# Two-layer hybrid model: delta-rule, retention and state-space mixers with MLPs

A Trainium2 kernel in Tile, and a series of changes to it. Each change is traced through the code, then its result is given.

The kernel keeps the activations in SBUF as two float32r parts, `xh` and `xl`, and each projection runs three matmuls per block (`mm3`) into PSUM tiles of tag `g`, with the weights split in the same way by `load_w`. Layer 0 runs delta-rule heads and retention pairs, layer 1 runs four state-space groups, and each mixer leaves its long-sequence result in DRAM `spill` tiles and its eight decode columns in `dmix`. `out_proj` then accumulates into `self.acc`, and `mlp` alternates `up` blocks with `down` blocks that add into the same tiles. The row statistics are summed in `ssq` and turned into `rstd_bc` by `rstd_from`. No semaphores are written by hand: order comes from the tracked reads and writes of tiles and from the slots of each tag, which are 3, 3 and 2 PSUM banks for `g`, `m` and `s`.

## The inputs

The reference program's inputs, by name, type and shape:

~~~text
x_prompt: float32 [1, 1024, 1024]
x_sample: float32 [8, 1, 1024]
state_gdn: float32 [1, 8, 4, 128, 128]
state_gdn_conv: float32 [1, 8, 3, 1536]
state_ret: float32 [1, 8, 4, 64, 128]
state_ssm: float32 [1, 8, 32, 128, 64]
state_ssm_conv: float32 [1, 8, 3, 3072]
norm_mix: float32 [2, 1024]
norm_mlp: float32 [2, 1024]
norm_final: float32 [1024]
w_in_hyb: float32 [1, 1024, 3592]
gdn_conv_w: float32 [1, 4, 1536]
gdn_a_log: float32 [1, 4]
gdn_dt_bias: float32 [1, 4]
gdn_norm_w: float32 [1, 128]
ret_norm_w: float32 [1, 512]
w_out_hyb: float32 [1, 1024, 1024]
w_in_ssm: float32 [1, 1024, 5152]
ssm_conv_w: float32 [1, 4, 3072]
ssm_conv_b: float32 [1, 3072]
ssm_dt_bias: float32 [1, 32]
ssm_a_log: float32 [1, 32]
ssm_d: float32 [1, 32]
ssm_norm_w: float32 [1, 2048]
w_out_ssm: float32 [1, 2048, 1024]
mlp_w1: float32 [2, 1024, 4096]
mlp_w2: float32 [2, 4096, 1024]
~~~

## The kernel

This version passes the check below. Parts that the changes do not touch are left out, as marked.

~~~python
import math
from contextlib import ExitStack
import numpy as np
import concourse.bass as bass
import concourse.tile as tile
from concourse import mybir
F32 = mybir.dt.float32
F32R = mybir.dt.float32r
BF16 = mybir.dt.bfloat16
AF = mybir.ActivationFunctionType
ALU = mybir.AluOpType
AX = mybir.AxisListType
PSUM = bass.MemoryType.PSUM
P = 128
T = 1032
SEQ = 1024
NDEC = 8
NW = 344
NSL = [slice(i * NW, (i + 1) * NW) for i in range(3)]
KT = 8
CH = 128
NCH = SEQ // CH
EPS = 1e-6
HID = 32
PAST = 8192
_VEC = {}
# ... lines 27 to 32 left out
NVEC = _off
HYB_ORDER = []
def _gdn_cols(h):
    return [h * 128, 512 + h * 128, 1024 + h * 128, 1536 + h * 128]
def _ret_cols(t):
    return ([2056 + t * 128, 2312 + t * 128] + [2568 + (2 * t + j) * 128 for j in range(2)]
            + [3080 + (2 * t + j) * 128 for j in range(2)])
for _c in (_gdn_cols(0), _gdn_cols(1), _ret_cols(0), _gdn_cols(2), _gdn_cols(3), _ret_cols(1)):
    HYB_ORDER += _c
OUT_ORDER = [0, 1, 4, 5, 2, 3, 6, 7]
MASK_STEPS = [2, 4, 8, 16, 32, 64]
HF = 15
SHF = 7
RC = {}
# ... lines 47 to 51 left out
RC_N = _off
class Kern:
    def __init__(self, ctx, tc, I, O):
        self.ctx, self.tc, self.nc, self.I, self.O = ctx, tc, tc.nc, I, O
        nc = self.nc
        self.cp = ctx.enter_context(tc.tile_pool(name="cp", bufs=1))
        self.wp = ctx.enter_context(tc.tile_pool(name="wp", bufs=1))
        self.xp = ctx.enter_context(tc.tile_pool(name="xp", bufs=1))
        self.pp = ctx.enter_context(tc.tile_pool(name="pp", bufs=1, space=PSUM))
        c0 = self.cp.tile([P, 516], F32, name="c0")
# ... lines 62 to 67 left out
        self.vec = self.cp.tile([P, NVEC], F32, name="vec")
        nc.sync.dma_start(self.vec, I["vec"])
        self.rstd_bc = self.cp.tile([P, T], F32, name="rstd_bc")
        self.xh = [self.xp.tile([P, T], F32R, name=f"xh{k}") for k in range(KT)]
        self.xl = [self.xp.tile([P, T], F32R, name=f"xl{k}") for k in range(KT)]
    def V(self, name, i=0, n=1):
        a = _VEC[name][0] + i
        return self.vec[:, a:a + n]
    def pg(self, n=NW):
        return self.pp.tile([P, 512], F32, tag="g", name="pg", bufs=3)
    def pm(self):
        return self.pp.tile([P, 512], F32, tag="m", name="pm", bufs=3)
    def load_w(self, src, n, normw=None, lo_eng=None):
        nc = self.nc
        raw = self.wp.tile([P, 512], F32, tag="raw", name="raw", bufs=3)
        nc.sync.dma_start(raw[:, :n], src)
        if normw is not None:
            r3 = raw[:, :n].rearrange("p (k c) -> p k c", k=4)
            nc.gpsimd.tensor_tensor(out=r3, in0=r3, in1=normw.unsqueeze(2).to_broadcast([P, 4, n // 4]), op=ALU.mult)
        hi = self.wp.tile([P, 512], F32R, tag="hl", name="whi", bufs=6)
        lo = self.wp.tile([P, 512], F32R, tag="hl", name="wlo", bufs=6)
        nc.scalar.copy(hi[:, :n], raw[:, :n])
        (lo_eng or nc.vector).tensor_tensor(out=lo[:, :n], in0=raw[:, :n], in1=hi[:, :n].bitcast(F32), op=ALU.subtract)
        return hi, lo
    def mm3(self, ps, whi, wlo, xhi, xlo, start, stop):
        t = self.nc.tensor
        t.matmul(ps, lhsT=whi, rhs=xhi, start=start, stop=False)
        t.matmul(ps, lhsT=whi, rhs=xlo, start=False, stop=False)
        t.matmul(ps, lhsT=wlo, rhs=xhi, start=False, stop=stop)
    def gemm_tile(self, src, M, normw, evict):
        pss = [self.pg() for n in range(3)]
        for kh in range(2):
            hi, lo = self.load_w(src[:, kh * 4 * M:(kh + 1) * 4 * M], 4 * M, None if normw is None else normw[:, kh * 4:kh * 4 + 4])
            for n in range(3):
                for k4 in range(4):
                    k = kh * 4 + k4
                    s = slice(k4 * M, (k4 + 1) * M)
                    self.mm3(pss[n][:M, :NW], hi[:, s], lo[:, s], self.xh[k][:, NSL[n]], self.xl[k][:, NSL[n]],
                             k == 0, k == KT - 1)
        for n in range(3):
            evict(n, pss[n][:M, :NW])
    def gemm_flush(self, src, ah, al, evict):
        for m in range(8):
            hi, lo = self.load_w(src[m], 512, None, self.nc.gpsimd)
            for n in range(3):
                ps = self.pg()
                for k in range(4):
                    s = slice(k * 128, k * 128 + 128)
                    self.mm3(ps[:, :NW], hi[:, s], lo[:, s], ah[k][:, NSL[n]], al[k][:, NSL[n]], k == 0, k == 3)
                evict(m, n, ps[:, :NW])
    def split_piece(self, m, n, src, ssq, tp):
        nc = self.nc
        s = NSL[n]
        nc.scalar.copy(self.xh[m][:, s], src)
        nc.vector.tensor_tensor(out=self.xl[m][:, s], in0=src, in1=self.xh[m][:, s].bitcast(F32), op=ALU.subtract)
        self.square_piece(m, n, src, ssq, tp)
    def square_piece(self, m, n, src, ssq, tp):
        nc = self.nc
        s = NSL[n]
        if m == 0:
            nc.scalar.activation(ssq[:, s], src, AF.Square)
        else:
            sq = tp.tile([P, NW], F32, tag="sq", name="sq", bufs=2)
            nc.scalar.activation(sq, src, AF.Square)
            nc.gpsimd.tensor_tensor(out=ssq[:, s], in0=ssq[:, s], in1=sq, op=ALU.add)
    def rsqrt(self, out, src, tp, name):
        n = out.shape[0]
        v = self.mhalf[:n]
        sh = list(out.shape)
        while len(v.shape) < len(sh):
            v = v.unsqueeze(2)
        self.nc.gpsimd.tensor_tensor(out=out, in0=src, in1=v.to_broadcast(sh), op=ALU.pow)
    def rstd_from(self, ssq, tp):
        nc = self.nc
        ps = self.pm()
        pv = ps[:, 0:504].rearrange("p (c k) -> p c k", c=9)
        for c in range(9):
            w = 128 if c < 8 else 8
            nc.tensor.matmul(pv[:w, c, :], lhsT=ssq[:, c * 128:c * 128 + w], rhs=self.ones[:, :56], start=True, stop=True)
        ms = tp.tile([P, 9], F32, tag="ms", name="ms", bufs=1)
        rs = tp.tile([P, 9], F32, tag="rs", name="rs", bufs=1)
        for sl, w in ((slice(0, 8), 128), (slice(8, 9), 8)):
            nc.vector.tensor_scalar(out=ms[:w, sl], in0=pv[:w, sl, 0], scalar1=1.0 / 1024, scalar2=EPS, op0=ALU.mult, op1=ALU.add)
            self.rsqrt(rs[:w, sl], ms[:w, sl], tp, "rs")
        for half in range(2):
            pb = self.pm()
            for j in range(4):
                c = half * 4 + j
                nc.tensor.matmul(pb[:, j * 128:(j + 1) * 128], lhsT=rs[:, c:c + 1].to_broadcast([P, P]), rhs=self.ident, start=True, stop=True)
            nc.scalar.copy(self.rstd_bc[:, half * 512:half * 512 + 512], pb)
        pb = self.pm()
        nc.tensor.matmul(pb[:, 0:8], lhsT=rs[:8, 8:9].to_broadcast([8, P]), rhs=self.ident[:8, :8], start=True, stop=True)
        nc.scalar.copy(self.rstd_bc[:, 1024:1032], pb[:, 0:8])
    def load_x(self):
        nc, tc = self.nc, self.tc
        with tc.tile_pool(name="lx", bufs=1) as tp:
            ssq = tp.tile([P, T], F32, name="ssq0")
            for m in range(KT):
                xr = tp.tile([P, T], F32, tag="xr", name="xr", bufs=4)
                nc.sync.dma_start(xr, self.I["xT"][:, m, :])
                for n in range(3):
                    self.split_piece(m, n, xr[:, NSL[n]], ssq, tp)
            self.rstd_from(ssq, tp)
    def softplus(self, out, x, tp, tag, bufs=None):
        nc = self.nc
        sh = list(x.shape)
        def t(n):
            return tp.tile(sh, F32, tag=tag if bufs else tag + n, name="sp" + n, bufs=bufs or 1)
# ... lines 176 to 188 left out
    def conv_silu(self, out, xc, st, wcol, bcol, tp):
        nc = self.nc
        c = out
        pr = c[:, 0:SEQ]
        de = c[:, SEQ:T]
        if bcol is None:
            nc.scalar.activation(pr, xc[:, 0:SEQ], AF.Copy, scale=wcol(0))
            nc.vector.tensor_scalar(out=de, in0=xc[:, 3 + SEQ:3 + T], scalar1=wcol(3), scalar2=None, op0=ALU.mult)
        else:
            nc.scalar.activation(pr, xc[:, 0:SEQ], AF.Identity, scale=wcol(0), bias=bcol)
            nc.vector.tensor_scalar(out=de, in0=xc[:, 3 + SEQ:3 + T], scalar1=wcol(3), scalar2=bcol, op0=ALU.mult, op1=ALU.add)
        for i in (1, 2, 3):
            nc.vector.scalar_tensor_tensor(out=pr, in0=xc[:, i:i + SEQ], scalar=wcol(i), in1=pr, op0=ALU.mult, op1=ALU.add)
        for i in range(3):
            nc.vector.scalar_tensor_tensor(out=de, in0=st[:, i, :], scalar=wcol(i), in1=de, op0=ALU.mult, op1=ALU.add)
        self.silu2(c, 1.0, tp)
    def silu2(self, x, scale, tp):
        for s in (slice(0, 516), slice(516, T)):
            th = tp.tile([P, 516], F32, tag="th", name="th", bufs=1)
            self.nc.scalar.activation(th, x[:, s], AF.Tanh, scale=scale)
            self.nc.vector.scalar_tensor_tensor(out=x[:, s], in0=th, scalar=1.0, in1=x[:, s], op0=ALU.add, op1=ALU.mult)
    def layer(self, l):
        tc = self.tc
        nk = 16 if l else 8
        with ExitStack() as es:
            dp = es.enter_context(tc.tile_pool(name=f"spill{l}", bufs=1, space=bass.MemoryType.DRAM))
            self.spill = [dp.tile([P, SEQ], F32, name=f"spill{l}_{k}") for k in range(nk)]
            op = es.enter_context(tc.tile_pool(name=f"dec{l}", bufs=1))
            self.dmix = op.tile([P, nk, NDEC], F32, name=f"dmix{l}")
            with tc.tile_pool(name=f"mix{l}", bufs=1, reuse_waits="tile") as gp:
                (self.ssm_mixers if l else self.hyb_mixers)(gp)
            ap = es.enter_context(tc.tile_pool(name=f"acc{l}", bufs=1, reuse_waits="tile"))
            self.acc = [ap.tile([P, T], F32, name=f"acc{l}_{m}") for m in range(KT)]
            if l:
                self.out_proj("wos", 4, list(range(16)))
            else:
                self.out_proj("woh", 2, OUT_ORDER)
            self.mlp(l, self.acc, l == 1)
    def load_mixed(self, k, tp, dec):
        nc = self.nc
        raw = tp.tile([P, T], F32, tag="mraw", name="mraw", bufs=2)
        nc.sync.dma_start(raw[:, 0:SEQ], self.spill[k])
        nc.gpsimd.tensor_scalar(out=raw[:, SEQ:T], in0=dec, scalar1=1.0, scalar2=None, op0=ALU.mult)
        hi = tp.tile([P, T], F32R, tag="mhl", name="mhi", bufs=16)
        lo = tp.tile([P, T], F32R, tag="mhl", name="mlo", bufs=16)
        nc.scalar.copy(hi, raw)
        nc.vector.tensor_tensor(out=lo, in0=raw, in1=hi.bitcast(F32), op=ALU.subtract)
        return hi, lo
    def hyb_mixers(self, gp):
# ... lines 238 to 240 left out
        wi = iter(range(28))
        def proj(dst, off=0):
            normw = self.V("mix0", 0, 8)
            def ev(n, ps):
                nc.vector.tensor_tensor(out=dst[:, off + n * NW:off + (n + 1) * NW], in0=ps, in1=self.rstd_bc[:, NSL[n]], op=ALU.mult)
            self.gemm_tile(I["wih"][next(wi)], 128, normw, ev)
        def gate(k):
            z = gp.tile([P, T], F32, tag="z", name="z", bufs=3)
            proj(z)
            self.silu2(z, 0.5, gp)
            nc.gpsimd.tensor_scalar(out=st["dz"][:, k, :], in0=z[:, SEQ:T], scalar1=1.0, scalar2=None, op0=ALU.mult)
            return z
        def head(h):
            feat = {}
            for i, kind in enumerate("qkv"):
                ti = i * 4 + h
                xc = gp.tile([P, 3 + T], F32, tag="xc", name="xc", bufs=2)
# ... lines 258 to 260 left out
                f = gp.tile([P, T], F32, tag="f", name="f" + kind, bufs=4)
# ... lines 262 to 267 left out
        def ret(t):
            rr = []
            for i in range(2):
                f = gp.tile([P, T], F32, tag="f", name="rf", bufs=4)
                normw = self.V("mix0", 0, 8)
                raw = gp.tile([P, 3 + T], F32, tag="xc", name="xr", bufs=2)
                proj(raw)
                for n in range(3):
                    cs = gp.tile([P, 2, NW], F32, tag="cs", name="cs", bufs=2)
                    nc.sync.dma_start(cs, I["rope"][n])
                    pp = self.pg()
                    nc.tensor.matmul(pp[:, :NW], lhsT=st["perm"], rhs=raw[:, NSL[n]], start=True, stop=True)
                    b = gp.tile([P, NW], F32, tag="rb", name="rb", bufs=1)
                    nc.vector.tensor_tensor(out=b, in0=pp[:, :NW], in1=cs[:, 1, :], op=ALU.mult)
                    nc.gpsimd.tensor_tensor(out=f[:, NSL[n]], in0=raw[:, NSL[n]], in1=cs[:, 0, :], op=ALU.mult)
                    nc.vector.tensor_tensor(out=f[:, NSL[n]], in0=f[:, NSL[n]], in1=b, op=ALU.add)
                nc.gpsimd.tensor_scalar(out=st["drqk"][:, i, t, :], in0=f[:, SEQ:T], scalar1=1.0, scalar2=None, op0=ALU.mult)
                rr.append(f)
            vv = []
            for j in range(2):
                f = gp.tile([P, T], F32, tag="f", name="rv", bufs=4)
                proj(f)
                nc.gpsimd.tensor_scalar(out=st["drv"][:, 2 * t + j, :], in0=f[:, SEQ:T], scalar1=1.0, scalar2=None, op0=ALU.mult)
                vv.append(f)
            gg = [gate(4 + 2 * t + j) for j in range(2)]
            if t == 1:
                self.ret_decode(gp, st)
# ... lines 295 to 298 left out
        head(1)
        ret(0)
        head(2)
        head(3)
        nc.sync.dma_start(O["gco"], st["gco"])
        nc.sync.dma_start(O["gsto"], st["gst"])
        self.gdn_decode(gp, st)
        ret(1)
    def gdn_setup(self, gp):
        nc, tc, I, O = self.nc, self.tc, self.I, self.O
        c1f = gp.tile([P, 7 * 128], F32, tag="f", name="c1f", bufs=4)
        nc.sync.dma_start(c1f, I["c1"])
        c1 = gp.tile([P, 7 * 128], BF16, name="c1")
        nc.vector.tensor_copy(c1, c1f)
        mask = {b: c1[:, i * 128:(i + 1) * 128] for i, b in enumerate([1] + MASK_STEPS)}
        gst = gp.tile([P, 12, 3, NDEC], F32, name="gst")
        nc.sync.dma_start(gst, I["gconv"])
        gco = gp.tile([P, 12, 11], F32, name="gco")
        cwh = gp.tile([P, 48], F32, name="cwh")
        nc.vector.tensor_scalar(out=cwh, in0=self.V("gcw", 0, 48), scalar1=0.5, scalar2=None, op0=ALU.mult)
        gnh = gp.tile([P, 5], F32, name="gnh")
        nc.vector.tensor_scalar(out=gnh, in0=self.V("gnw", 0, 5), scalar1=0.5, scalar2=None, op0=ALU.mult)
        dqkv = gp.tile([P, 3, 4, NDEC], F32, name="dqkv")
        dz = gp.tile([P, 8, NDEC], F32, name="dz")
        normw = self.V("mix0", 0, 8)
        ba = gp.tile([8, T], F32, tag="row", name="ba")
        self.gemm_tile(I["wba"], 8, normw, lambda n, ps: nc.vector.tensor_tensor(
            out=ba[:, NSL[n]], in0=ps, in1=self.rstd_bc[:8, NSL[n]], op=ALU.mult))
        bt = gp.tile([P, 9, 8], F32, name="bt")
# ... lines 328 to 334 left out
        beta = gp.tile([P, 9, 4], F32, name="beta")
        nc.scalar.activation(beta, bt[:, :, 0:4], AF.Tanh, scale=0.5)
        nc.vector.tensor_scalar(out=beta, in0=beta, scalar1=0.5, scalar2=0.5, op0=ALU.mult, op1=ALU.add)
        ga = gp.tile([P, 9, 4], F32, name="ga")
        nc.vector.tensor_tensor(out=ga, in0=bt[:, :, 4:8], in1=self.V("gdtb", 0, 4).unsqueeze(1).to_broadcast([P, 9, 4]), op=ALU.add)
        g = gp.tile([P, 9, 4], F32, name="g")
        self.softplus(g, ga, gp, "sp")
        ea = gp.tile([P, 4], F32, name="ea")
# ... lines 343 to 348 left out
        gc = gp.tile([P, 8, 4], F32, name="gc")
        gcf = gc.rearrange("p c h -> p (c h)")
        nc.scalar.copy(gcf, pc[:, 0:32])
        kdf = gp.tile([P, 8, 4], F32, name="kdf")
        nc.vector.tensor_tensor(out=kdf.rearrange("p c h -> p (c h)"), in0=pc[:, 32:64], in1=gcf, op=ALU.subtract)
        nc.scalar.activation(kdf, kdf, AF.Exp)
        egend = gp.tile([P, 8, 4], F32, name="egend")
        nc.scalar.activation(egend.rearrange("p c h -> p (c h)"), pc[:, 32:64], AF.Exp)
        egc = gp.tile([P, 8, 4], F32, name="egc")
        nc.scalar.activation(egc, gc, AF.Exp)
        nege = gp.tile([P, 8, 4], F32, name="nege")
        nc.vector.tensor_scalar(out=nege, in0=egc, scalar1=-1.0, scalar2=None, op0=ALU.mult)
        ghl = gp.tile([P, 8, 8], F32, name="ghl")
        ghr = gp.tile([P, 8, 4], F32R, name="ghr")
# ... lines 363 to 365 left out
        grow = gp.tile([8, SEQ], F32R, tag="row", name="grow")
# ... lines 367 to 371 left out
        sel = gp.tile([8, 4], F32R, name="sel")
# ... lines 373 to 375 left out
    def ps2(self):
        return self.pp.tile([P, 512], F32, tag="s", name="ps", bufs=2)
    def gdn_head(self, gp, h, feat, st):
# ... lines 379 to 381 left out
        def half(name):
            return gp.tile([P, 4, 128], F32, tag="hf", name=name, bufs=HF)
        def pair(name):
            return gp.tile([P, 2, 128], F32, tag="xw", name=name, bufs=6)
        def bc(x, n=4):
            return x.unsqueeze(2).to_broadcast([P, n, 128])
        def b3(x, n=4):
            return x.unsqueeze(1).to_broadcast([P, n, 128])
        def v3(x):
            return x.rearrange("p (c k) -> p c k", k=128)
        B = []
        for bi in range(2):
# ... lines 394 to 396 left out
            for kind in "kqv":
# ... lines 398 to 400 left out
                if kind == "v":
                    V = half("V")
# ... lines 403 to 406 left out
                ss = gp.tile([P, 4], F32, tag="ss" + kind, name="ss" + kind, bufs=2)
                v.tensor_reduce(out=ss, in_=sq, axis=AX.X, op=ALU.add)
                v.tensor_scalar(out=ss, in0=ss, scalar1=EPS, scalar2=None, op0=ALU.add)
                rr = gp.tile([P, 4], F32, tag="rr" + kind, name="rr" + kind, bufs=2)
# ... lines 411 to 427 left out
            DT = half("DT")
# ... lines 429 to 432 left out
            LT = half("LT")
            QD = half("QD")
# ... lines 435 to 444 left out
            XT = half("XT")
# ... lines 446 to 449 left out
        for b in MASK_STEPS:
            Xs, Ws = [], []
            for u, s in units:
# ... lines 453 to 455 left out
                X = pair("X")
                a.copy(X, v3(px[:, 0:256]))
                Xs.append(X)
            for (u, s), X in zip(units, Xs):
# ... lines 460 to 462 left out
                W = pair("W")
# ... lines 464 to 470 left out
        S = None
        for bi in range(2):
# ... lines 473 to 475 left out
            Y = gp.tile([P, 4, 128], F32, tag="Y", name="Y", bufs=3)
            for j in range(4):
                c = c0 + j
                def col(n):
                    return st[n][:, c, h:h + 1]
                p1 = self.ps2()
                if S is not None:
                    t.matmul(p1[:, 0:128], lhsT=u["kT"][:, j, :], rhs=S, start=True, stop=True)
                    t.matmul(p1[:, 128:256], lhsT=u["qT"][:, j, :], rhs=S, start=True, stop=True)
                    R = gp.tile([P, 128], F32, tag="R", name="R", bufs=2)
                    v.scalar_tensor_tensor(out=R, in0=p1[:, 0:128], scalar=col("nege"), in1=u["V"][:, j, :], op0=ALU.mult, op1=ALU.add)
                    yq = gp.tile([P, 128], F32, tag="yq", name="yq", bufs=2)
                    a.activation(yq, p1[:, 128:256], AF.Copy, scale=col("egc"))
                else:
                    R = u["V"][:, j, :]
                p2 = self.ps2()
                t.matmul(p2[:, 0:128], lhsT=u["XT"][:, j, :], rhs=R, start=True, stop=True)
                D = gp.tile([P, 128], F32, tag="D", name="D", bufs=2)
# ... lines 494 to 497 left out
                Sn = gp.tile([P, 128], F32, tag="S", name="S", bufs=3)
# ... lines 499 to 504 left out
                S = Sn
            sq = gp.tile([P, 4, 128], F32, tag="Y", name="sqy", bufs=3)
            a.activation(sq, Y, AF.Square)
            ss = gp.tile([P, 4], F32, tag="ssy", name="ssy", bufs=2)
            v.tensor_reduce(out=ss, in_=sq, axis=AX.X, op=ALU.add)
            v.tensor_scalar(out=ss, in0=ss, scalar1=1.0 / 128, scalar2=EPS, op0=ALU.mult, op1=ALU.add)
            rr = gp.tile([P, 4], F32, tag="rry", name="rry", bufs=2)
# ... lines 512 to 519 left out
    def gdn_decode(self, gp, st):
# ... lines 521 to 524 left out
        def small(name, sh):
            return gp.tile(sh, F32, name=name)
# ... lines 527 to 543 left out
        ps = self.pm()
        t.matmul(ps[:, 0:64], lhsT=self.ones[:8, :], rhs=bg.rearrange("p i h b -> p (i h b)"), start=True, stop=True)
        be = small("dbe", [P, 32])
        v.tensor_copy(be, ps[:, 0:32])
        eg = small("deg", [P, 32])
        a.activation(eg, ps[:, 32:64], AF.Exp)
        pr = small("dpr", [P, 32])
        v.tensor_tensor(out=pr, in0=kq[:, :, 0], in1=kq[:, :, 1], op=ALU.mult)
        pqk = self.pm()
        t.matmul(pqk[:, 0:32], lhsT=self.ones, rhs=pr, start=True, stop=True)
        S, pks = [], self.ps2()
        for h in range(4):
            for q in range(2):
                s = gp.tile([P, 4, 128], F32, tag="hf", name="dS", bufs=HF)
                nc.sync.dma_start(s, self.I["gstate"][h, :, q * 4:q * 4 + 4])
                S.append(s)
                for b in range(4):
                    i = h * 8 + q * 4 + b
                    t.matmul(pks[:, 2 * i:2 * i + 2], lhsT=s[:, b, :], rhs=kq[:, i, :], start=True, stop=True)
        pk3 = pks[:, 0:64].rearrange("p (i k) -> p i k", k=2)
        d = small("dd", [P, 32])
        v.tensor_tensor(out=d, in0=pk3[:, :, 0], in1=eg, op=ALU.mult)
        v.tensor_tensor(out=d, in0=dq[:, 2].rearrange("p h b -> p (h b)"), in1=d, op=ALU.subtract)
        v.tensor_tensor(out=d, in0=d, in1=be, op=ALU.mult)
        y = small("dy", [P, 32])
        v.tensor_tensor(out=y, in0=pk3[:, :, 1], in1=eg, op=ALU.mult)
        y2 = small("dy2", [P, 32])
        v.tensor_tensor(out=y2, in0=pqk[:, 0:32], in1=d, op=ALU.mult)
        v.tensor_tensor(out=y, in0=y, in1=y2, op=ALU.add)
        pt = self.pm()
        t.transpose(pt[:32, 0:128], d, ident)
        t.transpose(pt[:32, 128:256], kq[:, :, 0], ident)
        dkT = small("dkT", [32, 256])
        a.copy(dkT, pt[:32, 0:256])
        for i in range(8):
            dm = gp.tile([32, 4, 128], F32, tag="hf", name="dm", bufs=HF)
            v.tensor_tensor(out=dm, in0=dkT[:, 0:128].unsqueeze(1).to_broadcast([32, 4, 128]),
                            in1=ident[:32, i * 4:i * 4 + 4].unsqueeze(2).to_broadcast([32, 4, 128]), op=ALU.mult)
            g.tensor_tensor(out=S[i], in0=S[i], in1=eg[:, i * 4:i * 4 + 4].unsqueeze(2).to_broadcast([P, 4, 128]), op=ALU.mult)
            po = self.pm()
            t.matmul(po, lhsT=dkT[:, 128:256], rhs=dm.rearrange("p b v -> p (b v)"), start=True, stop=True)
            v.tensor_tensor(out=S[i], in0=S[i], in1=po.rearrange("p (b v) -> p b v", b=4), op=ALU.add)
            nc.gpsimd.dma_start(self.O["sgdn"][i // 2, :, i % 2 * 4:i % 2 * 4 + 4], S[i])
        self.decode_norm(gp, y, st["gnh"], [0] * 4, dz, 0, False)
    def decode_norm(self, gp, y, wh, wcols, dz, k0, centre):
        nc = self.nc
        v, a, t = nc.vector, nc.scalar, nc.tensor
        n = f"dn{k0}"
        if centre:
            pm = self.pm()
            t.matmul(pm[:, 0:32], lhsT=self.ones, rhs=y, start=True, stop=True)
            mean = gp.tile([P, 32], F32, name=n + "m")
            v.tensor_scalar(out=mean, in0=pm[:, 0:32], scalar1=1.0 / 128, scalar2=None, op0=ALU.mult)
            v.tensor_tensor(out=y, in0=y, in1=mean, op=ALU.subtract)
        sq = gp.tile([P, 32], F32, name=n + "s")
        a.activation(sq, y, AF.Square)
        ps = self.pm()
        t.matmul(ps[:32, 0:56], lhsT=sq, rhs=self.ones[:, :56], start=True, stop=True)
        rs = gp.tile([32, 1], F32, name=n + "r")
        v.tensor_scalar(out=rs, in0=ps[:32, 0:1], scalar1=1.0 / 128, scalar2=EPS, op0=ALU.mult, op1=ALU.add)
        self.rsqrt(rs, rs, gp, "dn")
        ps = self.pm()
        t.matmul(ps[:, 0:32], lhsT=rs[:, 0:1].to_broadcast([32, P]), rhs=self.ident[:32, :32], start=True, stop=True)
        v.tensor_tensor(out=y, in0=y, in1=ps[:, 0:32], op=ALU.mult)
        for h in range(4):
            v.scalar_tensor_tensor(out=self.dmix[:, k0 + h, :], in0=y[:, h * 8:h * 8 + 8], scalar=wh[:, wcols[h]:wcols[h] + 1],
                                   in1=dz[:, k0 + h, :], op0=ALU.mult, op1=ALU.mult)
    def ret_setup(self, gp, st):
        nc = self.nc
        c2 = gp.tile([P, RC_N], F32, name="c2")
        nc.sync.dma_start(c2, self.I["c2"])
        for n, (o, w) in RC.items():
            st[n] = c2[:, o:o + w]
        st["drqk"] = gp.tile([P, 2, 2, NDEC], F32, name="drqk")
        st["drv"] = gp.tile([P, 4, NDEC], F32, name="drv")
    def ret_pair(self, gp, t2, qf, kf, vf, gg, st):
# ... lines 620 to 622 left out
        def half(name):
            return gp.tile([P, 4, 128], F32, tag="hf", name=name, bufs=HF)
        def v3(x):
            return x.rearrange("p (c k) -> p c k", k=128)
        S = None
        for bi in range(2):
# ... lines 629 to 636 left out
            V = []
# ... lines 638 to 646 left out
            M = []
# ... lines 648 to 657 left out
            for j in range(4):
# ... lines 659 to 668 left out
                Sn = gp.tile([P, 128], F32, tag="S", name="rS", bufs=3)
# ... lines 670 to 673 left out
                S = Sn
            for j2 in range(2):
                k = 2 * t2 + j2
                yp = v3(p2[j2])
                mean = gp.tile([P, 4], F32, tag="rmean", name="rmean", bufs=2)
# ... lines 679 to 684 left out
                ss = gp.tile([P, 4], F32, tag="ssy", name="rss", bufs=2)
                v.tensor_reduce(out=ss, in_=sq, axis=AX.X, op=ALU.add)
                v.tensor_scalar(out=ss, in0=ss, scalar1=1.0 / 128, scalar2=EPS, op0=ALU.mult, op1=ALU.add)
                rr = gp.tile([P, 4], F32, tag="rry", name="rry", bufs=2)
# ... lines 689 to 696 left out
    def ret_decode(self, gp, st):
        nc = self.nc
        v, a, g, t = nc.vector, nc.scalar, nc.gpsimd, nc.tensor
        ident = self.ident
        def small(name, sh):
            return gp.tile(sh, F32, name=name)
        qm, km = small("rqm", [P, 2, 2, 8]), small("rkm", [P, 2, 2, 8])
        for i, dst in enumerate((qm, km)):
            v.tensor_tensor(out=dst, in0=st["drqk"][:, i].unsqueeze(2).to_broadcast([P, 2, 2, 8]),
                            in1=st["hmask"].unsqueeze(1).unsqueeze(3).to_broadcast([P, 2, 2, 8]), op=ALU.mult)
        v.tensor_scalar(out=km, in0=km, scalar1=0.125, scalar2=None, op0=ALU.mult)
        pr = small("rpr", [P, 32])
        v.tensor_tensor(out=pr, in0=qm.rearrange("p t h b -> p (t h b)"), in1=km.rearrange("p t h b -> p (t h b)"), op=ALU.mult)
        pqk = self.pm()
        t.matmul(pqk[:, 0:32], lhsT=self.ones, rhs=pr, start=True, stop=True)
        pk = self.ps2()
        S = []
        for t2 in range(2):
            for q in range(2):
                s = gp.tile([P, 4, 128], F32, tag="hf", name="drS", bufs=HF)
                nc.sync.dma_start(s, self.I["rstate"][t2, :, q * 4:q * 4 + 4])
                S.append(s)
                for b in range(4):
                    o = t2 * 16 + (q * 4 + b) * 2
                    t.matmul(pk[:, o:o + 2], lhsT=s[:, b, :], rhs=qm[:, t2, :, q * 4 + b], start=True, stop=True)
        y = small("rdy", [P, 4, 8])
        y2 = small("rdy2", [P, 32])
        drv = st["drv"].rearrange("p h b -> p (h b)")
        v.tensor_tensor(out=y2, in0=pqk[:, 0:32], in1=drv, op=ALU.mult)
        yf = y.rearrange("p h b -> p (h b)")
        v.tensor_tensor(out=y.rearrange("p (t h) b -> p t h b", t=2), in0=pk[:, 0:32].rearrange("p (t b h) -> p t h b", t=2, b=8, h=2),
                        in1=st["gam"].rearrange("p (t h) -> p t h", t=2).unsqueeze(3).to_broadcast([P, 2, 2, 8]), op=ALU.mult)
        v.tensor_tensor(out=yf, in0=yf, in1=y2, op=ALU.add)
        pt = self.pm()
        t.transpose(pt[:32, 0:128], drv, ident)
        t.transpose(pt[:32, 128:256], km.rearrange("p t h b -> p (t h b)"), ident)
        vk = small("rvk", [32, 256])
        a.copy(vk, pt[:32, 0:256])
        for i in range(4):
            t2 = i // 2
            dm = gp.tile([32, 4, 128], F32, tag="hf", name="rdm", bufs=HF)
            v.tensor_tensor(out=dm, in0=vk[:, 0:128].unsqueeze(1).to_broadcast([32, 4, 128]),
                            in1=st["bmask"][:32, i * 4:i * 4 + 4].unsqueeze(2).to_broadcast([32, 4, 128]), op=ALU.mult)
            po = self.pm()
            t.matmul(po, lhsT=vk[:, 128:256], rhs=dm.rearrange("p b v -> p (b v)"), start=True, stop=True)
            ss = S[i].rearrange("p b v -> p (b v)")
            v.scalar_tensor_tensor(out=ss, in0=ss, scalar=st["gcol"][:, t2:t2 + 1], in1=po, op0=ALU.mult, op1=ALU.add)
            nc.gpsimd.dma_start(self.O["sret"][t2, :, i % 2 * 4:i % 2 * 4 + 4], S[i])
        self.decode_norm(gp, yf, st["gnh"], [1, 2, 3, 4], st["dz"], 4, True)
    def mlp(self, l, acc, last):
        nc, tc, I = self.nc, self.tc, self.I
        normw = self.V("mlp%d" % l, 0, 8)
        with tc.tile_pool(name=f"mlp{l}", bufs=1, reuse_waits="tile") as tp:
            ssq = tp.tile([P, T], F32, name="ssqm")
            parts = {}
            def up(t):
                hi = tp.tile([P, T], F32R, tag="a2", name="ahi", bufs=14)
                lo = tp.tile([P, T], F32R, tag="a2", name="alo", bufs=14)
                parts[t] = (hi, lo)
                def ev(n, ps):
                    s = NSL[n]
                    r = tp.tile([P, NW], F32, tag="r", name="r", bufs=4)
                    nc.vector.scalar_tensor_tensor(out=r, in0=ps, scalar=0.0, in1=self.rstd_bc[:, s], op0=ALU.max, op1=ALU.mult)
                    nc.scalar.activation(hi[:, s], r, AF.Square)
                    nc.gpsimd.tensor_tensor(out=r, in0=r, in1=r, op=ALU.mult)
                    nc.vector.tensor_tensor(out=lo[:, s], in0=r, in1=hi[:, s].bitcast(F32), op=ALU.subtract)
                self.gemm_tile(I["w1"][l, t], 128, normw, ev)
            def down(b):
                ks = range(4 * b, 4 * b + 4)
                def ev(m, n, ps):
                    s = acc[m][:, NSL[n]]
                    nc.vector.tensor_tensor(out=s, in0=s, in1=ps, op=ALU.add)
                    if b == HID // 4 - 1:
                        if last:
                            self.square_piece(m, n, s, ssq, tp)
                        else:
                            self.split_piece(m, n, s, ssq, tp)
                self.gemm_flush(I["w2"][l, b], [parts[k][0] for k in ks], [parts[k][1] for k in ks], ev)
                for k in ks:
                    del parts[k]
            for t in range(HID):
                up(t)
                if t % 4 == 0 and t:
                    down(t // 4 - 1)
            down(HID // 4 - 1)
            self.rstd_from(ssq, tp)
            if last:
                for m in range(KT):
                    y = tp.tile([P, T], F32, tag="a2", name="yo", bufs=14)
                    nc.vector.scalar_tensor_tensor(out=y, in0=acc[m], scalar=self.V("fin", m), in1=self.rstd_bc, op0=ALU.mult, op1=ALU.mult)
                    nc.sync.dma_start(self.O["yT"][:, m, :], y)
    def out_proj(self, name, nblk, order):
        nc, tc = self.nc, self.tc
        with tc.tile_pool(name="op" + name, bufs=1, reuse_waits="tile") as tp:
            ssq = tp.tile([P, T], F32, name="ssq" + name)
            for blk in range(nblk):
                parts = [self.load_mixed(k, tp, self.dmix[:, k, :]) for k in order[blk * 4:blk * 4 + 4]]
                def ev(m, n, ps, blk=blk):
                    s = NSL[n]
                    o = self.acc[m][:, s]
                    if blk == 0:
                        nc.vector.tensor_tensor(out=o, in0=ps, in1=self.xh[m][:, s].bitcast(F32), op=ALU.add)
                        nc.gpsimd.tensor_tensor(out=o, in0=o, in1=self.xl[m][:, s].bitcast(F32), op=ALU.add)
                    else:
                        nc.vector.tensor_tensor(out=o, in0=o, in1=ps, op=ALU.add)
                    if blk == nblk - 1:
                        self.split_piece(m, n, o, ssq, tp)
                self.gemm_flush(self.I[name][blk], [p[0] for p in parts], [p[1] for p in parts], ev)
            self.rstd_from(ssq, tp)
    def ssm_setup(self, gp):
        nc, I = self.nc, self.I
        st = {}
        gst = gp.tile([P, 24, 3, NDEC], F32, name="sst")
        nc.sync.dma_start(gst, I["sconv"])
        st["gst"] = gst
        st["gco"] = gp.tile([P, 24, 11], F32, name="sco")
        cwh = gp.tile([P, 120], F32, name="scwh")
        nc.vector.tensor_scalar(out=cwh, in0=self.V("scw", 0, 120), scalar1=0.5, scalar2=None, op0=ALU.mult)
        st["cwh"] = cwh
        c3 = gp.tile([P, 128 + 64 + 8], F32, name="c3")
# ... lines 817 to 820 left out
        raw = gp.tile([32, T], F32, tag="row", name="dtraw", bufs=1)
# ... lines 822 to 824 left out
        x = gp.tile(sh, F32, tag="hf", name="sx", bufs=SHF)
# ... lines 826 to 833 left out
        dt = gp.tile(sh, F32, name="dt")
        self.softplus(dt, x, gp, "hf", SHF)
        ea = gp.tile([P, 32], F32, name="sea")
        nc.scalar.activation(ea, self.V("salog", 0, 32), AF.Exp)
        g = gp.tile(sh, F32, tag="hf", name="sg", bufs=SHF)
# ... lines 839 to 843 left out
        gc = gp.tile([P, 8, 32], F32, name="sgc")
        gcf = gc.rearrange("p c h -> p (c h)")
        nc.scalar.copy(gcf, pc[:, 0:256])
        kdf = gp.tile([P, 8, 32], F32, name="skdf")
        nc.vector.tensor_tensor(out=kdf.rearrange("p c h -> p (c h)"), in0=pc[:, 256:512], in1=gcf, op=ALU.subtract)
        nc.scalar.activation(kdf, kdf, AF.Exp)
        egend = gp.tile([P, 8, 32], F32, name="segend")
        nc.scalar.activation(egend.rearrange("p c h -> p (c h)"), pc[:, 256:512], AF.Exp)
        ghl = gp.tile([P, 8, 64], F32, tag="hf", name="sghl", bufs=SHF)
        ghr = gp.tile([P, 8, 32], F32R, tag="hf", name="sghr", bufs=SHF)
# ... lines 854 to 856 left out
        grow = gp.tile([64, SEQ], F32R, tag="row", name="sgrow", bufs=1)
# ... lines 858 to 862 left out
        sel = gp.tile([64, 32], F32R, name="ssel")
        nc.vector.tensor_tensor(out=sel, in0=self.ident[:64, 0:32], in1=self.ident[:64, 32:64], op=ALU.add)
        gd = gp.tile([8, 8, 32], F32, tag="hf", name="gd", bufs=SHF)
# ... lines 866 to 869 left out
        egb = gp.tile([P, 8, 32], F32, name="egb")
        nc.scalar.activation(egb.rearrange("p b h -> p (b h)"), pd[:, 0:256], AF.Exp)
        pt = self.pm()
        nc.tensor.transpose(pt[:32, 0:8], dt[:8, 8, :], self.ident[:8, :8])
        nc.tensor.transpose(pt[:32, 8:16], g[:8, 8, :], self.ident[:8, :8])
        dg = gp.tile([32, 16], F32, name="dgd")
        nc.scalar.copy(dg, pt[:32, 0:16])
        st.update(dt=dt, gc=gc, kdf=kdf, egend=egend, grow=grow, sel=sel, egb=egb, dg=dg)
        return st
    def ssm_mixers(self, gp):
        nc, I, O = self.nc, self.I, self.O
        st = self.ssm_setup(gp)
        normw = self.V("mix1", 0, 8)
        def conv_tile(dst, ti):
            xc = gp.tile([P, 3 + T], F32, tag="xc", name="sxc", bufs=2)
            nc.gpsimd.memset(xc[:, 0:3], 0.0)
            def ev(n, ps):
                nc.vector.tensor_tensor(out=xc[:, 3 + n * NW:3 + (n + 1) * NW], in0=ps, in1=self.rstd_bc[:, NSL[n]], op=ALU.mult)
            self.gemm_tile(I["wis"][ti // 4 * 10 + ti % 4 if ti < 16 else ti % 4 * 10 + ti // 4], 128, normw, ev)
            nc.gpsimd.tensor_scalar(out=st["gco"][:, ti, :], in0=xc[:, 3 + 1021:3 + 1032], scalar1=1.0, scalar2=None, op0=ALU.mult)
            self.conv_silu(dst, xc, st["gst"][:, ti], lambda i: st["cwh"][:, ti * 4 + i:ti * 4 + i + 1],
                           st["cwh"][:, 96 + ti:97 + ti], gp)
        def xbc(g):
            x = gp.tile([P, 4, T], F32, tag="x", name="x", bufs=2)
            for i in range(4):
                conv_tile(x[:, i, :], g * 4 + i)
            B = gp.tile([P, T], F32, tag="bc", name="B", bufs=3)
            conv_tile(B, 16 + g)
            C = gp.tile([P, T], F32, tag="bc", name="C", bufs=3)
            conv_tile(C, 20 + g)
            return x, B, C
        def gates(g, x):
            for i in range(4):
                z = gp.tile([P, T], F32, tag="z", name="sz", bufs=2)
                def ev(n, ps, z=z):
                    nc.vector.scalar_tensor_tensor(out=z[:, NSL[n]], in0=ps, scalar=0.5, in1=self.rstd_bc[:, NSL[n]], op0=ALU.mult, op1=ALU.mult)
                self.gemm_tile(I["wis"][g * 10 + 6 + i], 128, normw, ev)
                self.silu2(z, 1.0, gp)
                nc.gpsimd.tensor_tensor(out=x[:, i, :], in0=x[:, i, :], in1=z, op=ALU.mult)
            self.ssd_norm(gp, g, x)
            for i in range(4):
                nc.gpsimd.dma_start(self.spill[g * 4 + i], x[:, i, 0:SEQ])
        cur = xbc(0)
        for g in range(4):
            self.ssd_group(gp, g, *cur, st)
            nxt = xbc(g + 1) if g < 3 else None
            gates(g, cur[0])
            cur = nxt
        nc.sync.dma_start(O["sco"], st["gco"])
        nc.sync.dma_start(O["ssto"], st["gst"])
    def ssd_norm(self, gp, g, x):
        nc = self.nc
        v, a, t = nc.vector, nc.scalar, nc.tensor
        ps = self.ps2()
        pv = ps[:, 0:504].rearrange("p (c k) -> p c k", c=9)
        for c in range(9):
            w = 128 if c < 8 else 8
            cs = slice(c * 128, c * 128 + w)
            sq = gp.tile([P, 4, 128], F32, tag="hf", name="nsq", bufs=SHF)
            a.activation(sq[:, :, 0:w], x[:, :, cs], AF.Square)
            nc.gpsimd.tensor_tensor(out=sq[:, 0:2, 0:w], in0=sq[:, 0:2, 0:w], in1=sq[:, 2:4, 0:w], op=ALU.add)
            nc.gpsimd.tensor_tensor(out=sq[:, 0, 0:w], in0=sq[:, 0, 0:w], in1=sq[:, 1, 0:w], op=ALU.add)
            t.matmul(pv[:w, c, :], lhsT=sq[:, 0, 0:w], rhs=self.ones[:, :56], start=True, stop=True)
        rs = gp.tile([P, 9], F32, tag="nrs", name="nrs", bufs=2)
# ... lines 934 to 948 left out
    def ssd_group(self, gp, g, x, B, C, st):
# ... lines 950 to 953 left out
        def half(name):
            return gp.tile([P, 512], F32, tag="hf", name=name, bufs=SHF)
        def h64(ap):
            return ap.unsqueeze(2).to_broadcast([P, 8, 64])
        def v64(ap):
            return ap.rearrange("p (h k) -> p h k", h=8)
        selg = gp.tile([64, 8, 64], F32R, tag="selg", name="selg", bufs=1)
# ... lines 961 to 963 left out
        S = None
        for u in range(4):
# ... lines 966 to 980 left out
            sc = gp.tile([P, 2, 128], F32, tag="sc", name="sc", bufs=2)
            bt = gp.tile([P, 2, 128], F32, tag="bt", name="bt", bufs=1)
# ... lines 983 to 989 left out
            E = [gp.tile([P, 8, 128], F32, tag="E", name="E", bufs=2) for j in range(2)]
# ... lines 991 to 1003 left out
            EG = gp.tile([P, 4, 256], F32, tag="EG", name="EG", bufs=1)
# ... lines 1005 to 1012 left out
            for j in range(2):
# ... lines 1014 to 1032 left out
                Sn = gp.tile([P, 512], F32, tag="S", name="S", bufs=2)
# ... lines 1034 to 1038 left out
                S = Sn
        nc.gpsimd.dma_start(self.O["pssm"][g], S)
    def ssd_decode(self, gp, g, x, B, C, st, half, selg):
# ... lines 1042 to 1046 left out
        def small(name, sh, dt=F32):
            return gp.tile(sh, dt, tag="d" + name, name="d" + name, bufs=1)
# ... lines 1049 to 1081 left out
        b24 = gp.tile([24, 8, 128], F32R, tag="E", name="b24", bufs=2)
# ... lines 1083 to 1106 left out
def build(tc, I, O):
    with ExitStack() as ctx:
        k = Kern(ctx, tc, I, O)
        k.load_x()
        k.layer(0)
        k.layer(1)
# ... lines 1113 to 1128 left out
    def put(name, arr):
        o, w = RC[name]
        c2[:arr.shape[0], o:o + w] = arr.reshape(arr.shape[0], w)
# ... lines 1132 to 1155 left out
def pack(inp):
    f = np.float32
    A = {k: np.asarray(v) for k, v in inp.items()}
# ... lines 1159 to 1161 left out
    def tile_m(w, c, n=128):
        k = w.shape[0] // P
        return w[:, c:c + n].reshape(k, P, n).transpose(1, 0, 2).reshape(P, k * n)
# ... lines 1165 to 1167 left out
    def flush(w):
        nb = w.shape[0] // 512
        return w.reshape(nb, 4, P, 8, P).transpose(0, 3, 2, 1, 4).reshape(nb, 8, P, 512)
# ... lines 1171 to 1186 left out
    def put(name, arr):
        a, b = _VEC[name]
        vec[:, a:b] = arr.reshape(b - a, P).T
# ... lines 1190 to 1208 left out
OUTS = {"yT": (P, KT, T), "pgdn": (4, P, P), "gco": (P, 12, 11), "gsto": (P, 12, 3, NDEC), "pret": (2, P, P),
# ... lines 1210 to 1214 left out
    def conv(co, old, n):
        new = co.transpose(2, 1, 0).reshape(11, n)
        old = old.transpose(3, 2, 1, 0).reshape(NDEC, 3, n)
        return new[None, None, 0:3], np.concatenate([old[:, 1:], new[3:][:, None]], 1)[None]
# ... lines 1219 to 1226 left out
def kernel(**inputs):
    import concourse.bacc as bacc
    from concourse.bass_utils import run_bass_kernel_spmd
    arrays = pack(inputs)
    nc = bacc.Bacc("TRN2", target_bir_lowering=False, num_devices=1)
    I = {n: nc.dram_tensor(n, a.shape, mybir.dt.from_np(a.dtype), kind="ExternalInput").ap() for n, a in arrays.items()}
    O = {n: nc.dram_tensor("o_" + n, s, F32, kind="ExternalOutput").ap() for n, s in OUTS.items()}
    with tile.TileContext(nc) as tc:
        build(tc, I, O)
    r = run_bass_kernel_spmd(nc, [arrays], core_ids=[0]).results[0]
    return unpack({n: r["o_" + n] for n in OUTS})
~~~

## The check

Each version is built for the chip and then run in the instruction-level simulator with its race detector on. The run must end, and the outputs must be finite and agree with the reference within bounds. A version can fail by a data race (a PSUM bank conflict among them), a semaphore race, a deadlock, NaN or inf, wrong values, a read of memory that it has not written, or a refusal by the build. The simulator fills memory that was never written with NaN and refuses most reads of bytes that still belong to an earlier tile. Tile gives a tile its slot at its first write; tiles of one tag take their slots in the order in which the code first writes them, while other ready work may be reordered; a deadlock over slots is found when the kernel is built.

## Change 1, to the kernel above

~~~diff
--- before.py
+++ after.py
@@ -77,15 +77,16 @@
         return self.pp.tile([P, 512], F32, tag="g", name="pg", bufs=3)
     def pm(self):
         return self.pp.tile([P, 512], F32, tag="m", name="pm", bufs=3)
-    def load_w(self, src, n, normw=None, lo_eng=None):
+    def load_w(self, src, n, normw=None, lo_eng=None, dst=None):
         nc = self.nc
         raw = self.wp.tile([P, 512], F32, tag="raw", name="raw", bufs=3)
         nc.sync.dma_start(raw[:, :n], src)
         if normw is not None:
             r3 = raw[:, :n].rearrange("p (k c) -> p k c", k=4)
             nc.gpsimd.tensor_tensor(out=r3, in0=r3, in1=normw.unsqueeze(2).to_broadcast([P, 4, n // 4]), op=ALU.mult)
-        hi = self.wp.tile([P, 512], F32R, tag="hl", name="whi", bufs=6)
-        lo = self.wp.tile([P, 512], F32R, tag="hl", name="wlo", bufs=6)
+        if dst is None:
+            dst = [self.wp.tile([P, 512], F32R, tag="hl", name=nm, bufs=6) for nm in ("whi", "wlo")]
+        hi, lo = dst
         nc.scalar.copy(hi[:, :n], raw[:, :n])
         (lo_eng or nc.vector).tensor_tensor(out=lo[:, :n], in0=raw[:, :n], in1=hi[:, :n].bitcast(F32), op=ALU.subtract)
         return hi, lo
@@ -127,7 +128,7 @@
         if m == 0:
             nc.scalar.activation(ssq[:, s], src, AF.Square)
         else:
-            sq = tp.tile([P, NW], F32, tag="sq", name="sq", bufs=2)
+            sq = tp.tile([P, 384], F32, tag="sq", name="sq", bufs=2)[:, :NW]
             nc.scalar.activation(sq, src, AF.Square)
             nc.gpsimd.tensor_tensor(out=ssq[:, s], in0=ssq[:, s], in1=sq, op=ALU.add)
     def rsqrt(self, out, src, tp, name):
@@ -767,24 +768,61 @@
                     s = acc[m][:, NSL[n]]
                     nc.vector.tensor_tensor(out=s, in0=s, in1=ps, op=ALU.add)
                     if b == HID // 4 - 1:
-                        if last:
-                            self.square_piece(m, n, s, ssq, tp)
-                        else:
-                            self.split_piece(m, n, s, ssq, tp)
+                        self.split_piece(m, n, s, ssq, tp)
                 self.gemm_flush(I["w2"][l, b], [parts[k][0] for k in ks], [parts[k][1] for k in ks], ev)
                 for k in ks:
                     del parts[k]
+            def finish(b):
+                pr = [parts.pop(4 * b + k) for k in range(4)]
+                ws = []
+                for m in range(KT):
+                    dst = None
+                    if m < 5:
+                        w = tp.tile([P, T], F32R, tag="a2", name="wfin", bufs=14)
+                        dst = (w[:, 0:512], w[:, 512:1024])
+                    ws.append(self.load_w(I["w2"][l, b, m], 512, None, nc.gpsimd, dst))
+                for s0, s1 in ((0, 384), (384, 768), (768, T)):
+                    s = slice(s0, s1)
+                    for m in range(KT):
+                        hi, lo = ws[m]
+                        ps = self.pg()
+                        for k in range(4):
+                            w = slice(k * 128, k * 128 + 128)
+                            self.mm3(ps[:, :s1 - s0], hi[:, w], lo[:, w], pr[k][0][:, s], pr[k][1][:, s], k == 0, k == 3)
+                        nc.vector.tensor_tensor(out=acc[m][:, s], in0=acc[m][:, s], in1=ps[:, :s1 - s0], op=ALU.add)
+                        sq = tp.tile([P, 384], F32, tag="sq", name="sqf", bufs=2)[:, :s1 - s0]
+                        if m == 0:
+                            nc.scalar.activation(ssq[:, s], acc[m][:, s], AF.Square)
+                        else:
+                            nc.scalar.activation(sq, acc[m][:, s], AF.Square)
+                            nc.gpsimd.tensor_tensor(out=ssq[:, s], in0=ssq[:, s], in1=sq, op=ALU.add)
+                    n = (s1 - s0 + 127) // 128
+                    ps = self.pm()
+                    ms = tp.tile([P, 3], F32, tag="ms", name="msf", bufs=2)
+                    nc.vector.memset(ms, 1.0)
+                    for c in range(n):
+                        w = min(128, s1 - s0 - c * 128)
+                        nc.tensor.matmul(ps[:w, c * 56:c * 56 + 56], lhsT=ssq[:, s0 + c * 128:s0 + c * 128 + w], rhs=self.ones[:, :56], start=True, stop=True)
+                        nc.vector.tensor_scalar(out=ms[:w, c:c + 1], in0=ps[:w, c * 56:c * 56 + 1], scalar1=1.0 / 1024, scalar2=EPS, op0=ALU.mult, op1=ALU.add)
+                    rs = tp.tile([P, 3], F32, tag="rs", name="rsf", bufs=2)
+                    self.rsqrt(rs, ms, tp, "rs")
+                    pb = self.pm()
+                    for c in range(n):
+                        w = min(128, s1 - s0 - c * 128)
+                        nc.tensor.matmul(pb[:, c * 128:c * 128 + w], lhsT=rs[:w, c:c + 1].to_broadcast([w, P]), rhs=self.ident[:w, :w], start=True, stop=True)
+                    for m in range(KT):
+                        y = acc[m][:, s]
+                        nc.vector.scalar_tensor_tensor(out=y, in0=y, scalar=self.V("fin", m), in1=pb[:, :s1 - s0], op0=ALU.mult, op1=ALU.mult)
+                        nc.sync.dma_start(self.O["yT"][:, m, s], y)
             for t in range(HID):
                 up(t)
                 if t % 4 == 0 and t:
                     down(t // 4 - 1)
-            down(HID // 4 - 1)
-            self.rstd_from(ssq, tp)
             if last:
-                for m in range(KT):
-                    y = tp.tile([P, T], F32, tag="a2", name="yo", bufs=14)
-                    nc.vector.scalar_tensor_tensor(out=y, in0=acc[m], scalar=self.V("fin", m), in1=self.rstd_bc, op0=ALU.mult, op1=ALU.mult)
-                    nc.sync.dma_start(self.O["yT"][:, m, :], y)
+                finish(HID // 4 - 1)
+            else:
+                down(HID // 4 - 1)
+                self.rstd_from(ssq, tp)
     def out_proj(self, name, nblk, order):
         nc, tc = self.nc, self.tc
         with tc.tile_pool(name="op" + name, bufs=1, reuse_waits="tile") as tp:
~~~

For the last layer, the final `down` and the output loop become `finish`, which keeps the last block's weights in SBUF, walks three column slices, and normalises and stores each in place. Two things are to be checked: whether the `a2` and `hl` slots hold all eight weight pairs beside the live `parts`, and whether every element of `ms`, `rs` and `pb` read in each slice is written first.

After `up(28)` the loop calls `down(6)`, which deletes `parts` 24 to 27. At `finish(7)` only `parts` 28 to 31 are live, which is 8 of the 14 `a2` slots. `wfin` is made for `m < 5` and brings the count to 13. The pairs for m = 5, 6 and 7 take 6 `hl` slots, exactly `bufs=6`; no `load_w` follows, so holding them through three slices blocks nothing. A `raw` tile is free after its copy and its subtraction.

The slices are 384, 384 and 264 wide, so `n` is 3 each time and the last chunk has w = 8. `nc.vector.memset(ms, 1.0)` fills all of [128, 3] before the narrower writes, so `self.rsqrt(rs, ms, tp, "rs")` reads and writes whole tiles. `ps` is written and read on the same `[:w]` rows. `pb` receives 128 + 128 + w columns on 128 partitions, exactly the `:s1 - s0` that is read. `ssq[:, s]` is set at `m == 0` before the additions. Stored columns of `acc` are not touched by a later slice.

Verdict: it passes the check.

Result: the version passed the check.

## Change 2, to the kernel above

~~~diff
--- before.py
+++ after.py
@@ -275,7 +275,7 @@
                 for n in range(3):
                     cs = gp.tile([P, 2, NW], F32, tag="cs", name="cs", bufs=2)
                     nc.sync.dma_start(cs, I["rope"][n])
-                    pp = self.pg()
+                    pp = self.pm()
                     nc.tensor.matmul(pp[:, :NW], lhsT=st["perm"], rhs=raw[:, NSL[n]], start=True, stop=True)
                     b = gp.tile([P, NW], F32, tag="rb", name="rb", bufs=1)
                     nc.vector.tensor_tensor(out=b, in0=pp[:, :NW], in1=cs[:, 1, :], op=ALU.mult)
@@ -290,8 +290,6 @@
                 nc.gpsimd.tensor_scalar(out=st["drv"][:, 2 * t + j, :], in0=f[:, SEQ:T], scalar1=1.0, scalar2=None, op0=ALU.mult)
                 vv.append(f)
             gg = [gate(4 + 2 * t + j) for j in range(2)]
-            if t == 1:
-                self.ret_decode(gp, st)
             self.ret_pair(gp, t, rr[0], rr[1], vv, gg, st)
             for j in range(2):
                 nc.gpsimd.dma_start(self.spill[4 + 2 * t + j], gg[j][:, 0:SEQ])
~~~

The rotation product `pp` in `ret` moves from the PSUM tag `g` to the tag `m`, and the call of `ret_decode` at `t == 1` is removed. Two things are to be checked: whether the three slots of tag `m` serve `pp` without a cyclic wait, and whether `O["sret"]` and `dmix[:, 4:8, :]` are written before anything reads them.

In `ret`, `pp` is written by one matmul and read by one instruction, the product into `b`. The only tile taken between them is `b` of tag `rb`, whose earlier holder was last read by the preceding piece's addition into `f`. So the release of a `pp` depends only on code before the next one, and the three slots of `m` serve it without a cycle.

The columns `dmix[:, 4:8, :]` are written by `decode_norm` when it is called with `k0` = 4, and that call is the last line of `ret_decode`. The stores to `O["sret"]` are in the same function. The diff deletes the line that calls it. `gdn_decode` still calls `decode_norm` with `k0` = 0, which fills columns 0 to 3.

`OUT_ORDER` begins 0, 1, 4, 5, so the first block of `out_proj` calls `load_mixed(4, ...)`. Its gpsimd `tensor_scalar` with `in0=dec` reads `dmix[:, 4, :]`, bytes that `dmix` never wrote and that are left from earlier use of that memory. The missing `O["sret"]` would be seen only after the run.

Verdict: it reads memory that it has not written, or goes out of bounds.

Result: the version read memory that it had not written, or went out of bounds.

~~~text
RuntimeError: Attempt to read data for sbuf tensor dmix0_267 (id: 57) accessed memory that's potentially conflicting with
  - ssq0_91 (line 164, 
~~~

## Change 3, on top of change 1

~~~diff
--- before.py
+++ after.py
@@ -747,7 +747,7 @@
     def mlp(self, l, acc, last):
         nc, tc, I = self.nc, self.tc, self.I
         normw = self.V("mlp%d" % l, 0, 8)
-        with tc.tile_pool(name=f"mlp{l}", bufs=1, reuse_waits="tile") as tp:
+        with tc.tile_pool(name=f"mlp{l}", bufs=1) as tp:
             ssq = tp.tile([P, T], F32, name="ssqm")
             parts = {}
             def up(t):
@@ -768,7 +768,10 @@
                     s = acc[m][:, NSL[n]]
                     nc.vector.tensor_tensor(out=s, in0=s, in1=ps, op=ALU.add)
                     if b == HID // 4 - 1:
-                        self.split_piece(m, n, s, ssq, tp)
+                        if last:
+                            self.square_piece(m, n, s, ssq, tp)
+                        else:
+                            self.split_piece(m, n, s, ssq, tp)
                 self.gemm_flush(I["w2"][l, b], [parts[k][0] for k in ks], [parts[k][1] for k in ks], ev)
                 for k in ks:
                     del parts[k]
~~~

The `mlp` pool is opened without `reuse_waits="tile"`, and `ev` in `down` again chooses `square_piece` or `split_piece` by `last`. Two things are to be checked: whether every reuse of a slot in the `mlp` pool under the default waits follows the last access of the earlier tile without a cyclic wait, and whether each path through `down` and `finish` leaves `ssq`, `xh` and `xl` as later code needs.

The `mlp` pool rotates `a2` (14), `r` (4), `sq` (2), `ms` and `rs`. An `ahi`/`alo` pair is last read in the `down` or `finish` of its block. Fourteen slots hold seven pairs, so the pair of `up(7)` waits for pairs of block 0, whose reads in `down(0)` stand right after `up(4)`. `finish` needs 8 + 5 = 13 slots. An `r` is last read inside its own `ev`, and `sq` by the next addition. A release depends on all accessors of the tile, and every such wait points back in the code. `wp` already rotates `raw` and `hl` under the default. The accesses of `out_proj` to memory given up also precede.

The loop calls `down` with b = 0 to 6, and `down(HID // 4 - 1)` stands only in the `else`. For `last` the restored branch is therefore never entered, and `finish` sets `ssq` over columns 0 to 384, 768 and 1032 itself. For layer 0, `last` is false, so `split_piece` writes `xh`, `xl` and `ssq` for all eight `m`, and `rstd_from` follows. In layer 1, `finish` reads neither `xh` nor `xl`.

Verdict: it passes the check.

Result: the version passed the check.

## Change 4, to the kernel above

~~~diff
--- before.py
+++ after.py
@@ -879,13 +879,14 @@
     def ssm_mixers(self, gp):
         nc, I, O = self.nc, self.I, self.O
         st = self.ssm_setup(gp)
+        wi = iter(range(40))
         normw = self.V("mix1", 0, 8)
         def conv_tile(dst, ti):
             xc = gp.tile([P, 3 + T], F32, tag="xc", name="sxc", bufs=2)
             nc.gpsimd.memset(xc[:, 0:3], 0.0)
             def ev(n, ps):
                 nc.vector.tensor_tensor(out=xc[:, 3 + n * NW:3 + (n + 1) * NW], in0=ps, in1=self.rstd_bc[:, NSL[n]], op=ALU.mult)
-            self.gemm_tile(I["wis"][ti // 4 * 10 + ti % 4 if ti < 16 else ti % 4 * 10 + ti // 4], 128, normw, ev)
+            self.gemm_tile(I["wis"][next(wi)], 128, normw, ev)
             nc.gpsimd.tensor_scalar(out=st["gco"][:, ti, :], in0=xc[:, 3 + 1021:3 + 1032], scalar1=1.0, scalar2=None, op0=ALU.mult)
             self.conv_silu(dst, xc, st["gst"][:, ti], lambda i: st["cwh"][:, ti * 4 + i:ti * 4 + i + 1],
                            st["cwh"][:, 96 + ti:97 + ti], gp)
~~~

In `ssm_mixers`, `conv_tile` takes its block of `I["wis"]` from a running counter `wi` instead of computing the index from `ti`. Two things are to be checked: whether `next(wi)` yields, for each `ti` in every group, the block that the earlier expression named, and whether `conv_tile` and `gates`, which indexes `g * 10 + 6 + i`, together read each block once.

`conv_tile` is called six times per group: with ti = 4g to 4g + 3, then 16 + g, then 20 + g. The removed expression gives g * 10 + 0 to 3 for the first four, g * 10 + 4 for `B` and g * 10 + 5 for `C`. The counter advances only in `conv_tile`, so group 0 takes blocks 0 to 5, which agrees. Group 1 takes 6 to 11 where 10 to 15 belong, group 2 takes 12 to 17 for 20 to 25, and group 3 takes 18 to 23 for 30 to 35.

`gates` does not draw from `wi`; it reads g * 10 + 6 + i, which is 6 to 9, 16 to 19, 26 to 29 and 36 to 39. Blocks 6 to 9 and 16 to 19 are thus read twice, and 24, 25 and 30 to 35 are never read.

Only 24 of the 40 numbers are drawn and every block has the same shape, so it builds and runs. For groups 1 to 3, `xc` holds projections by foreign weights. They pass into `st["gco"]`, the scan states in `O["pssm"]` and, through `spill`, into `yT`.

Verdict: it gives wrong values.

Result: the version gave wrong values.

~~~text
output 0 (1, 1024, 1024): relative error 6.470e-01 (under 2e-2 is asked for); farthest at (0, 415, 81): 1.1431314945220947 for -2.260188341140747
output 1 (8, 1, 1024): relative error 3.648e-01 (under 2e-2 is asked for); farthest at (1, 0, 1005): -0.8884868025779724 for 0.7948065400123596
output 2 (1, 1, 4, 128, 128): relative error 2.764e-06 (under 2e-2 is asked for); farthest at (0, 0, 0, 91, 61): 0.6376680135726929 for 0.6376638412475586
output 3 (1, 1, 3, 1536): relative error 4.465e-07 (under 2e-2 is asked for); farthest at (0, 0, 0, 169): -0.007935982197523117 for -0.007933378219604492
output 4 (1, 1, 4, 64, 128): relative error 6.259e-07 (under 2e-2 is asked for); farthest at (0, 0, 3, 51, 29): 1.744185209274292 for 1.7441813945770264
[cut]
~~~
